# A change to a kernel

A Trainium2 kernel in raw Bass. Each change is traced through the code before it is run; then its result is given, and at the end why.

## The inputs

From the reference program:

~~~python
D_MODEL = 1024
BATCH = 1
SEQ = 256
DEPTH = 1
MEM_LEN = 256
MEM_HEADS = 4
MEM_HEAD_DIM = D_MODEL // MEM_HEADS
A_HEADS = 8
A_HEAD_DIM = 64
A_WIDTH = A_HEADS * A_HEAD_DIM
MOBA_BLOCK = 256
MOBA_TOPK = 3
B_HEADS = 4
B_QK_DIM = 64
B_V_DIM = 2 * B_QK_DIM
B_QK_WIDTH = B_HEADS * 2 * B_QK_DIM
B_WIDTH = B_HEADS * B_V_DIM
MIX_WIDTH = A_WIDTH + B_WIDTH
IN_WIDTH = 3 * A_WIDTH + 2 * B_QK_WIDTH + B_WIDTH
IN_SPLITS = [A_WIDTH, 2 * A_WIDTH, 3 * A_WIDTH, 3 * A_WIDTH + B_QK_WIDTH, 3 * A_WIDTH + 2 * B_QK_WIDTH]
N_ATT_HEADS = A_HEADS + B_HEADS
REL_BUCKETS = 32
REL_MAX_DIST = 128
D_FF = -(-8 * D_MODEL // (3 * 256)) * 256
Q_BLOCK = 128
EPS = 1e-6
NEG_INF = -1e30
DEPTH_2 = 2
HEAD_DIM = 64
ATTN_Q_HEADS = 8
ATTN_KV_HEADS = 2
ATTN_GROUP = ATTN_Q_HEADS // ATTN_KV_HEADS
WINDOW = 128
ATTN_BLOCK = 128
ROPE_THETA = 10000.0
ATTN_WIDTH = ATTN_Q_HEADS * HEAD_DIM
KV_WIDTH = ATTN_KV_HEADS * HEAD_DIM
CONV_WIDTH = D_MODEL // 2
SHORT_CONV_K = 3
GLA_HEADS = 4
def setup_inputs(seed=0):
    out = dict(first_inputs(seed))
    for name, value in second_inputs(seed + 1).items():
        if name != "x":
            out[name + "_2"] = value
    return out
def setup_inputs(seed=0):
    import zlib
    import numpy as np
    out = dict(_drawn_inputs(seed))
    spreads = {}
    factors = {'moba_out_g': 3.037,
     'diff_subln_g': 3.437,
     'cross_norm_g': 8.0,
     'mem_norm_g': 8.0,
     'ffn_norm_g': 3.022,
     'ffn_conv_b_2': 3.083,
     'ple_norm_2': 5.677,
     'hy_q_norm_2': 8.0,
     'hy_k_norm_2': 8.0,
     'gla_gate_bias_2': 2.961,
     'gla_o_norm_2': 3.019,
     'hy_sinks_2': 6.493}
    for name, (base, spread) in spreads.items():
        noise = np.random.default_rng([zlib.crc32(name.encode()), seed]).standard_normal(out[name].shape)
        drawn = base * np.exp(spread * noise) if base else spread * noise
        out[name] = __import__('jax').numpy.asarray(drawn.astype(out[name].dtype))
    for name, factor in factors.items():
        out[name] = (out[name] * factor).astype(out[name].dtype)
    return out
~~~

## The kernel

This version passes the check below. Parts that the changes do not touch are left out, as marked.

~~~python
from contextlib import ExitStack
import math
import numpy as np
import concourse.bass as bass
from concourse import mybir
F32 = mybir.dt.float32
F32R = mybir.dt.float32r
I32 = mybir.dt.int32
U8 = mybir.dt.uint8
ALU = mybir.AluOpType
ACT = mybir.ActivationFunctionType
AX_X = mybir.AxisListType.X
P = 128
T = 256
TT = T // P
DM = 1024
KT = DM // P
FF = 2816
FT = FF // P
U = 3
# ... lines 21 to 33 left out
PAIRS = FT // 2
LAG = 2
# ... lines 36 to 57 left out
FIRST, COUNT, FIRST_OUT = {}, {}, {}
_c = _o = 0
for _name, _k, _outputs in PHASES:
    FIRST[_name], COUNT[_name], FIRST_OUT[_name] = _c, _k, _o
# ... lines 62 to 83 left out
class Counts:
    def __init__(self, engine):
        self.engine, self.taken, self.sent = engine, {}, {}
        self.per_turn = {}
    def next(self, sem, events=1):
        self.taken[sem] = self.taken.get(sem, 0) + events
        return self.taken[sem]
    def one(self, sem):
        self.sent[sem] = self.sent.get(sem, 0) + 1
        return 1
# ... lines 94 to 122 left out
def program(nc, io, out):
    with ExitStack() as stack:
        place = {"at": (nc.sbuf_base + 31) // 32 * 32}
        def at(name, offset, shape, dtype=F32):
            return nc.alloc_sbuf_tensor_at(name, [P] + shape, dtype, offset=offset)
# ... lines 128 to 133 left out
        W_AT = place["at"]
# ... lines 135 to 141 left out
        def tiles_at(name, offset, tiles):
            first = offset % 32 // 4
            room = at(name, offset // 32 * 32, [tiles * T + 8], F32R)
            return room[:, first:first + tiles * T].rearrange("p (k t) -> p k t", t=T)
        def parts_at(name, offset):
            first = offset % 32 // 4
# ... lines 148 to 199 left out
        H = place["at"]
        H_SIZE = 52 * 1024 + 256
        TR = H + H_SIZE
        TR_SIZE = 17 * 1024 + 512
        assert TR + TR_SIZE <= nc.sbuf_usable_end, (TR + TR_SIZE, nc.sbuf_usable_end)
        KB = 1024
        MOVED = (DISTANCE - (H - W_AT)) % 256
        qkv = at("qkv", H, [20, T])
        v_tok = at("v_tok", H + 24 * KB, [TT, DM])
# ... lines 209 to 211 left out
        mem_v = (at("mem_v_hi", H + 16 * KB, [TT, DM], F32R), at("mem_v_lo", H + 24 * KB, [TT, DM], F32R))
        probs_m = tuple(tiles_at(name, start + DISTANCE, KT).rearrange("p (h a) t -> p h (a t)", a=2)
                        for name, start in (("probs_m_hi", H + 44 * KB), ("probs_m_lo", TR)))
        att_b = at("att_b", H + 12 * KB, [TT, 4 * P])
        bias_tab = at("bias_tab", TR, [ATT_HEADS, 2 * P])
        mem_k = tuple(tiles_at(name, TR + DISTANCE + offset * KB, KT) for name, offset in (("mem_k_hi", 8), ("mem_k_lo", 0)))
        still = at("still", TR + 12 * KB, [T])
# ... lines 219 to 230 left out
        gated_z = at("gated_z", TR, [2, U, T])
        gate_z, up_z = gated_z[:, 0, :, :], gated_z[:, 1, :, :]
        gate_act = at("gate_act", TR + 6 * KB, [U, T])
        hid = at("hid", TR + 9 * KB, [U, T])
        CONV_T = 2 + T
        conv_in = at("conv_in", TR, [2, 2, CONV_T])
        conv_out = at("conv_out", TR + 4128, [2, 2, T])
        conv_gelu = at("conv_gelu", TR + 4128 + 4 * KB, [2, T])
        conv_hid = at("conv_hid", TR + 4128 + 6 * KB, [2, T])
        conv_tap = at("conv_tap", B_AT, [2, 2, T])
        p_hi, p_lo = (tiles_at(name, H + MOVED + offset * KB, 2) for name, offset in (("p_hi", 46), ("p_lo", 48)))
        p_in = at("p_in", H + 50 * KB + 256, [2, T])
# ... lines 243 to 248 stand in the diff
        hy_cos = at("hy_cos", H + 19 * KB, [5, T])
        hy_kmean = at("hy_kmean", H + 24 * KB, [T])
        hy_krough = at("hy_krough", H + 25 * KB, [T])
        hy_knewton = at("hy_knewton", TR + 4128, [T])
# ... lines 253 to 257 left out
        hy_conv_in = at("hy_conv_in", TR, [4, CONV_T])
        hy_conv = at("hy_conv", TR + 4128, [4, T])
        hy_att = at("hy_att", TR + 4128 + 4 * KB, [4, T])
        hy_sink = at("hy_sink", TR + 4128 + 8 * KB, [2, 8])
        hy_qscale = at("hy_qscale", TR + 4128 + 8 * KB + 64, [2, 8])
        hy_qmean, hy_qrough, hy_qnewton = (at(name, TR + 4128 + 8 * KB + 128 + 64 * i, [TT * 8]) for i, name in enumerate(
            ("hy_qmean", "hy_qrough", "hy_qnewton")))
        rstd_mem_sq = at("rstd_mem_sq", TR + 12 * KB + 512, [T])
        rope_i = at("rope_i", TR + 14 * KB, [T], I32)
        hy_eps = at("hy_eps", TR + 15 * KB, [T])
        rope_a = at("rope_a", TR + 15 * KB, [T])
        rope_n = at("rope_n", TR + 16 * KB, [T])
        rope_r = at("rope_r", TR + 12 * KB, [2, T])
        gla = at("gla", H, [24, T])
        gla_v = at("gla_v", H + 24 * KB, [TT, DM])
# ... lines 273 to 276 left out
        gla_w = [at("gla_w0", H + 46 * KB, [4, T]), at("gla_w1", TR + 8 * KB, [4, T])]
        gla_lr = at("gla_lr", H + 50 * KB, [T])
        gla_o = at("gla_o", TR, [8, T])
        gla_z = at("gla_z", TR + 12 * KB, [4, T])
        gla_wlr = at("gla_wlr", TR + 16 * KB, [KT, 16])
        gla_q = at("gla_q", TR, [4, TT, 3 * P // 2])
        gla_up = at("gla_up", COS_AT, [512])
        gla_ot = at("gla_ot", TR + 8 * KB, [TT, DM])
        o_square, o_rstd = row_sum[:, 0, :], row_rec[:, 1, :]
        o_mean, o_rough, o_newton = row_max[:, 0, :], neg_max[:, 0, :], row_rec[:, 0, :]
        gla_wlr_both = at("gla_wlr_both", TR + 16 * KB + 512, [KT, LR_ROWS], F32R)
# ... lines 288 to 290 left out
        G = [g_banks[:, i, :] for i in range(U)]
        D = [d_banks[:, i, :] for i in range(4)] + [g_banks[:, U, :]]
# ... lines 293 to 295 left out
        def sem(name):
            return stack.enter_context(nc.semaphore(name))
        loaded = [sem(f"loaded{i}") for i in range(U)]
        hi_done, lo_done = sem("hi_done"), sem("lo_done")
        piece_loaded = [sem(f"piece_loaded{i}") for i in range(4)]
        piece_hi, piece_lo, got_table = sem("piece_hi"), sem("piece_lo"), sem("got_table")
        chunk_done, evicted = sem("chunk_done"), sem("evicted")
        full_dve, full_act = sem("full_dve"), sem("full_act")
        att_full, att_drained = sem("att_full"), sem("att_drained")
        drained_dve, drained_act = sem("drained_dve"), sem("drained_act")
        x_ready, x_gated = sem("x_ready"), sem("x_gated")
        x_hi_done, x_split = sem("x_hi_done"), sem("x_split")
        sq_done, sq_total, sq_for_pe, att_squared = sem("sq_done"), sem("sq_total"), sem("sq_for_pe"), sem("att_squared")
        mean_done, rough_done = sem("mean_done"), sem("rough_done")
        max_done, exp_done, probs_done = sem("max_done"), sem("exp_done"), sem("probs_done")
        mixed_ready = sem("mixed_ready")
        bank_hi = sem("bank_hi")
        lam_dots_done, lam_exp_done = sem("lam_dots_done"), sem("lam_exp_done")
        act_done, tap_done, conv_done = sem("act_done"), sem("tap_done"), sem("conv_done")
        hid_done, hid_hi_done, hid_split = sem("hid_done"), sem("hid_hi_done"), sem("hid_split")
        p_hi_done, p_split = sem("p_hi_done"), sem("p_split")
        angles_done, rope_done, qk_gained, qk_rotated, sink_done = (
            sem(s) for s in ("angles_done", "rope_done", "qk_gained", "qk_rotated", "sink_done"))
        bias_row = sem("bias_row")
        scales_ready, heads_squared = sem("scales_ready"), sem("heads_squared")
        level_read = sem("level_read")
        hy_half_lo = sem("hy_half_lo")
        lr_full, lr_hi_done, lr_split, o_squared = sem("lr_full"), sem("lr_hi_done"), sem("lr_split"), sem("o_squared")
        lr_ready, logit_done, soft_done, decay_done, expo_done, level_ready, gla_scores_done, silu_done = (
            sem(s) for s in ("lr_ready", "logit_done", "soft_done", "decay_done", "expo_done", "level_ready",
                             "gla_scores_done", "silu_done"))
        got_x = [sem(f"got_x{i}") for i in range(KT // 2)]
        got_const, got_par, got_conv, got_mem, got_bias, got_small, got_rope, got_p, got_gla, got_swap, got_kswap = (sem(s) for s in (
            "got_const", "got_par", "got_conv", "got_mem", "got_bias", "got_small", "got_rope", "got_p", "got_gla", "got_swap", "got_kswap"))
        still_ready, ones_ready = sem("still_ready"), sem("ones_ready")
        half_done, half_evicted = sem("half_done"), sem("half_evicted")
# ... lines 332 to 337 stand in the diff
                return name[:, i:i + 1]
            c = PCOL[name] + i
            return par[:, c:c + 1]
        def weights_of(part, c, slot, cols=slice(0, CHUNK)):
            at_col = start_col(c)
            return part[:, slot, at_col + cols.start:at_col + cols.stop]
# ... lines 344 to 385 left out
        def _(sp):
            count = Counts(sp)
            def load(c, slot):
                if reused(c):
                    sp.wait_ge(lo_done, c - (U - 1))
                sp.dma_start(raw[:, slot, :], io["weights"][bass.ds(c, 1)].rearrange("o p c -> p (o c)")).then_inc(loaded[slot], 16)
            def swap_quarters(tiles):
                for i in range(4):
                    there, here = i * 32, (i ^ 1) * 32
                    sp.dma_start(hy_swap[there:there + 32, tiles, :], hy_qk[here:here + 32, tiles, :]).then_inc(got_swap, 16)
            def stream(first, last):
                count.each(last - first, lambda i, im: load(i + first, (im + first) % U))
            sp.dma_start(par[:, 0:N_PARAM], io["par"][:, 0:N_PARAM]).then_inc(got_par, 16)
            for i in range(PIECES[0]):
                landed = loaded[0] if i == PIECES[0] - 1 else piece_loaded[i]
                sp.dma_start(raw[:, 0, piece(0, i)], io["weights"][0][:, piece(0, i)]).then_inc(landed, 16)
            sp.dma_start(onehot[0:N_BUCKETS + 1, :], io["onehot"]).then_inc(got_table, 16)
            sp.dma_start(table[0:N_BUCKETS, :], io["rel_bias_table"]).then_inc(got_table, 16)
            for i in range(PIECES[1]):
                landed = loaded[1] if i == PIECES[1] - 1 else piece_loaded[PIECES[0] - 1 + i]
                sp.dma_start(raw[:, 1, piece(1, i)], io["weights"][1][:, piece(1, i)]).then_inc(landed, 16)
            load(2, 2)
            sp.dma_start(const[:], io["const"]).then_inc(got_const, 16)
            lambdas = io["diff_lambda"].rearrange("l a b -> (l a b)").partition_broadcast(P)
            sp.dma_start(lam_in[:].rearrange("p a b -> p (a b)"), lambdas).then_inc(got_small, 16)
            sp.dma_start(sinks[:], io["hy_sinks_2"].rearrange("l h -> (l h)").partition_broadcast(P)).then_inc(got_small, 16)
            for c in range(3, 5):
                load(c, c % U)
            sp.dma_start(mem_t[:], io["mem_t"]).then_inc(got_mem, 16)
            sp.wait_ge(drained_act, 1)
            copies = bias_rows[0:ATT_HEADS, :].unsqueeze(1).broadcast_to([ATT_HEADS, SKEW, N_DIST])
            sp.dma_start(bias_dram.rearrange("s (h c) -> h s c", h=ATT_HEADS), copies).then_inc(bias_stored, 16)
            load(5, 5 % U)
            load(6, 6 % U)
            sp.wait_ge(bias_stored, 16)
            width = ATT_HEADS * N_DIST
            step = P // SKEW
            for r in (0, 4, 1, 5, 2, 6, 3, 7):
                skewed = bass.AP(bias_dram.tensor, P - 1 - r, [[width - step, SKEW], [N_DIST, ATT_HEADS], [1, 2 * P]])
                sp.dma_start(bias_tab[r:P:step], skewed).then_inc(got_bias, 16)
            stream(7, FIRST["up0"] + U)
            sp.dma_start(par[:, CONV_COL:N_PCOLS], io["par"][:, CONV_COL:N_PCOLS]).then_inc(got_conv, 16)
            sp.dma_start(rope_i[:], io["positions_2"].rearrange("b s -> (b s)").partition_broadcast(P)).then_inc(got_rope, 16)
            stream(FIRST["up0"] + U, FIRST["hy_in"] + 7)
            sp.wait_ge(evicted, FIRST_OUT["hy_in"] + 2)
            swap_quarters(slice(0, 4))
            sp.wait_ge(qk_gained, 1)
# ... lines 433 to 435 left out
            sp.wait_ge(qk_rotated, 1)
            for i in range(2):
                sp.dma_start(hy_kswap[(1 - i) * 64:(2 - i) * 64, :], hy_qk[i * 64:(i + 1) * 64, 4, :]).then_inc(got_kswap, 16)
            stream(FIRST["hy_in"] + 9, FIRST["ffn1"] + FT)
            sp.dma_start(p_in[:], io["p_t"][0]).then_inc(got_p, 16)
            stream(FIRST["ffn1"] + FT, FIRST["gla_in"])
            sp.dma_start(gla_wlr[:], io["gla_w_lr"]).then_inc(got_gla, 16)
            sp.dma_start(gla_up[0:UP_ROWS, :], io["gla_up"]).then_inc(got_gla, 16)
# ... lines 444 to 449 stand in the diff
            for i, (part, tokens) in enumerate(parts):
                sp.wait_ge(x_gated, GATED + i + 1)
                sp.dma_start(out[:, part, tokens], x[:, part, tokens]).then_inc(out_stored, 16)
            sp.wait_ge(out_stored, 16 * (len(parts) + 1))
        @block.tensor
        def _(pe):
# ... lines 456 to 458 left out
            def acquire(b):
                if b in free_at:
                    pe.wait_ge(*free_at[b])
# ... lines 462 to 467 left out
            def mm(out, lhsT, rhs, start=True, stop=True):
                return pe.matmul(out, lhsT, rhs, start=start, stop=stop, skip_group_check=True)
            def turn(out, src, n=P):
                return pe.transpose(out, src, ident[0:n, 0:n])
            def chunk(name, j, jm, moving, fresh=False, between=None, at_k=None, order=range(KT), in_d=None, half=None):
                c, n = j + FIRST[name], j + FIRST_OUT[name]
                slot, bank = (FIRST[name] + jm) % U, G[(FIRST_OUT[name] + jm) % U]
# ... lines 475 to 479 left out
                if in_d is not None:
                    bank = D[in_d]
                    acquire(in_d)
# ... lines 483 to 485 left out
                for k in order:
# ... lines 487 to 496 left out
                    for f in range(2):
                        cols = slice(k * 2 * P + f * P, k * 2 * P + (f + 1) * P)
                        to = bank[:, f * T:(f + 1) * T]
                        mm(to, weights_of(w_hi, c, slot, cols), moving[0][:, k, :], k == order[0] and f == 0, False)
                        mm(to, weights_of(w_hi, c, slot, cols), moving[1][:, k, :], False, False)
                        last = mm(to, weights_of(w_lo, c, slot, cols), moving[0][:, k, :], False, k == order[-1])
# ... lines 503 to 506 left out
            def chunk_halves(name, j, moving):
                c, n = j + FIRST[name], j + FIRST_OUT[name]
                slot = c % U
                pe.wait_ge(lo_done, c + 1)
                pe.wait_ge(evicted, n - (U - 1))
                acquire(STAT)
                for f, (bank, done) in enumerate(((G[n % U], half_done), (D[STAT], chunk_done))):
                    for k in range(KT):
                        cols = slice(k * 2 * P + f * P, k * 2 * P + (f + 1) * P)
                        to = bank[:, 0:T]
                        mm(to, weights_of(w_hi, c, slot, cols), moving[0][:, k, :], k == 0, False)
                        mm(to, weights_of(w_hi, c, slot, cols), moving[1][:, k, :], False, False)
                        last = mm(to, weights_of(w_lo, c, slot, cols), moving[0][:, k, :], False, k == KT - 1)
                    last.then_inc(done, 1)
                free_at[STAT] = (evicted, n + 1)
            def chunk_tokens(name, j, x_parts, half, between=None, at_k=None):
                c, n = j + FIRST[name], j + FIRST_OUT[name] - half
                slot = c % U
                pe.wait_ge(lo_done, c + 1)
                for t in range(TT):
# ... lines 527 to 529 left out
                    for i in range(KT // 2):
                        if t * KT // 2 + i == at_k:
                            between()
                        k, cols = half * (KT // 2) + i, slice(i * 4 * P, (i + 1) * 4 * P)
                        x_hi, x_lo = (part[:, k, t * P:(t + 1) * P] for part in x_parts)
                        mm(to, x_hi, weights_of(w_hi, c, slot, cols), k == 0, False)
# ... lines 536 to 544 stand in the diff
                    to = D[f // 2][:, (f % 2) * T:(f % 2 + 1) * T]
                    cols = slice(h * DM + f * P, h * DM + (f + 1) * P)
                    m_hi, m_lo = (tile_at(m, k0 + h) for m in moving)
                    mm(to, weights_of(w_hi, c, slot, cols), m_hi, first and h == 0 and f % 2 == 0, False)
                    mm(to, weights_of(w_hi, c, slot, cols), m_lo, False, False)
                    last = mm(to, weights_of(w_lo, c, slot, cols), m_hi, False, final and h == 1)
                    if final and h == 1 and f in (1, 3, 5) and to_x:
                        fill(f // 2, last, full_dve, x_ready)
                last.then_inc(chunk_done, 1)
                if final and to_x:
                    fill(3, None, None, x_ready)
            def parts_sum(to, first=True):
                mm(to, ones_r[:], sum_hi, first, False)
                return mm(to, ones_r[:], sum_lo, False, True)
            def plain_sum(squares=SQUARES, bank=STAT):
                pe.wait_ge(sq_total, count.next(sq_total))
                acquire(bank)
                fill(bank, mm(D[bank][:, 0:T], ones, squares[0][:, 0:T]), full_dve, mean_done)
            def norm_sum(bank=STAT):
                pe.wait_ge(sq_total, count.next(sq_total))
                acquire(bank)
# ... lines 566 to 741 left out
            def ffn(moving):
                count.each(FT, gated_chunk)
                def body(j, jm):
                    pe.wait_ge(hid_split, count.next(hid_split, 2))
                    first, final = (isinstance(j, int) and j == end for end in (0, COUNT["down0"] - 1))
                    chunk_k(j + FIRST["down0"], (FIRST["down0"] + jm) % U, (hid_hi, hid_lo), j * 2, first, final, True)
                count.each(COUNT["down0"], body)
            def conv_ffn(layer, moving):
                name = f"ffn{layer}"
                assert (FIRST_OUT[name] - 1) % U == 0
                def up(p, u):
                    place = up_place(p, u)
                    slot = (FIRST[name] + (place if isinstance(p, int) else u - LAG)) % U
# ... lines 755 to 775 left out
                def down(d):
                    place = down_place(d)
                    slot = (FIRST[name] + (place if isinstance(d, int) else 2 * LAG + 2)) % U
                    pe.wait_ge(hid_split, count.next(hid_split))
                    first, final = (isinstance(d, int) and d == end for end in (0, PAIRS - 1))
# ... lines 781 to 802 left out
            def query_sums(t):
                tokens = slice(t * P, (t + 1) * P)
                mm(D[3][:, t * 8:(t + 1) * 8], hy_eps[0:1, tokens], ones[0:1, 0:8], t == 0, False)
                for f in range(4):
                    last = mm(D[3][:, t * 8 + 2 * f:t * 8 + 2 * f + 2], hy_rot[:, f, tokens], half_ones[:, 0:P:64], False, True)
                return last
            def sums_and_values():
                fill(3, query_sums(1), full_dve, mean_done)
                pe.wait_ge(evicted, FIRST_OUT["hy_in"] + 3)
                acquire(1)
# ... lines 813 to 828 left out
            def first_hy_out():
                c, bank = FIRST["hy_out"], D[0]
                pe.wait_ge(lo_done, c + 1)
                acquire(0)
# ... lines 833 to 846 left out
                            last = product(k, w_hi, 1, f, stop=k == pairs[-1][1])
                last.then_inc(chunk_done, 1)
            first_hy_out()
            for j in range(1, COUNT["hy_out"]):
                chunk("hy_out", j, j % U, HO, in_d=j, half=hy_half_lo if j == 1 else None)
# ... lines 852 to 863 stand in the diff
                c, n = j + FIRST[name], j + FIRST_OUT[name]
                if 0 in tiles:
                    pe.wait_ge(lo_done, c + 1)
                    pe.wait_ge(evicted, n - (U - 1))
                for k in tiles:
# ... lines 869 to 875 left out
                if KT - 1 in tiles:
# ... lines 877 to 882 left out
            def scores_across():
                pe.wait_ge(level_ready, count.next(level_ready))
                acquire(0)
# ... lines 886 to 888 left out
            def low_rank(tiles):
                for k in tiles:
# ... lines 891 to 893 left out
            def low_rank_ahead():
                pe.wait_ge(lr_split, count.next(lr_split))
                acquire(0)
# ... lines 897 to 959 left out
            for h in range(4):
                acquire(h)
# ... lines 962 to 967 left out
            def turn_gla(heads):
                for h in heads:
                    acquire(h)
                    for f in range(2):
                        for t in range(TT):
                            last = turn(D[h][:, f * T + t * P:f * T + (t + 1) * P], gla_ot[:, t, (2 * h + f) * P:(2 * h + f + 1) * P])
                    last.then_inc(full_dve, 1)
                    free_at[h] = (x_split, count.taken[x_split] + 2 * (h + 1))
            gla_chunk(10)
            chunk("gla_in", 11, 11 % U, GLA, between=lambda: turn_gla(range(4)), at_k=1)
# ... lines 978 to 983 stand in the diff
            count.per_turn = {s: 16 for s in loaded}
            def fn(out, in_, func=ACT.Copy, **kw):
                return act.activation(out, in_, func, **kw)
            def split_hi(c, slot):
                if isinstance(c, int) and c >= CHUNKS:
                    return
                act.wait_ge(loaded[slot], count.next(loaded[slot], 16))
                if reused(c):
                    act.wait_ge(chunk_done, c - (U - 1))
                fn(weights_of(w_hi, c, slot), raw[:, slot, :]).then_inc(hi_done, 1)
# ... lines 994 to 999 left out
            def hi_parts(moving, first, src, gains=None):
                for f in range(len(src)):
                    scale = {} if gains is None else {"scale": gains[f]}
                    fn(moving[0][:, first + f, :], src[f], **scale).then_inc(x_hi_done, 1)
# ... lines 1004 to 1061 left out
            for i in range(KT // 2):
                act.dma_start(x[:, 2 * i:2 * i + 2, :], io["x_t"][:, 2 * i:2 * i + 2, :]).then_inc(got_x[i], 16)
# ... lines 1064 to 1198 left out
            def queries_and_keys(i):
                act.wait_ge(chunk_done, FIRST["hy_in"] + i + 1)
                bank = G[(FIRST_OUT["hy_in"] + i) % U]
                tiles = slice(2 * i, min(2 * i + 2, 5))
                fn(flat(hy_rot[:, tiles, :]), bank[:, 0:(tiles.stop - tiles.start) * T], ACT.Square).then_inc(sq_for_pe, 1)
# ... lines 1204 to 1266 left out
            def conv_ffn(layer, ple_moving):
# ... lines 1268 to 1318 left out
                fn(flat(p_hi), flat(p_in)).then_inc(p_hi_done, 1)
# ... lines 1320 to 1322 left out
                prep(x_ready, ple_moving, "ple_norm_2", (layer - 1) * KT)
                ahead(f"proj{layer}", 0, 0)
                gate = f"gate{layer}"
                ahead(gate, 0, 0)
                rough_rstd()
                act.preload_act_table(ACT.Sigmoid)
                for j in range(COUNT[gate] - 1):
# ... lines 1330 to 1335 stand in the diff
                    if layer == 1:
                        act.wait_ge(x_gated, count.next(x_gated))
                        prep_pair(GLA, "mix_norm_2", KT, x, j)
                for f in range(2):
                    if f == 1 and layer == 2:
                        act.wait_ge(half_evicted, count.next(half_evicted))
                        fn(ple_sig[:, 1, 1, 0:P], ple_z[:, 1, 1, 0:P], ACT.Sigmoid).then_inc(act_done, 1)
                        act.wait_ge(evicted, out_count(gate, 3))
                        fn(ple_sig[:, 1, 1, P:T], ple_z[:, 1, 1, P:T], ACT.Sigmoid).then_inc(act_done, 1)
# ... lines 1345 to 1349 left out
                    fn(ple_sig[:, 1, f, :], ple_z[:, 1, f, :], ACT.Sigmoid).then_inc(act_done, 1)
                    if layer == 1:
                        act.wait_ge(x_gated, count.next(x_gated))
                        hi_parts(GLA, 6 + f, [x[:, 6 + f, :]], [pcol("mix_norm_2", KT + 6 + f)])
                if layer == 1:
# ... lines 1355 to 1443 left out
        def _(dve):
            count = Counts(dve)
            def mul(out, a, b):
                return dve.tensor_tensor(out, a, b, ALU.mult)
            def add(out, a, b):
                return dve.tensor_tensor(out, a, b, ALU.add)
            def sub(out, a, b):
                return dve.tensor_tensor(out, a, b, ALU.subtract)
            def fused(out, a, scalar, b, op0, op1):
                return dve.scalar_tensor_tensor(out, a, scalar, b, op0, op1)
            def split_lo(c, slot):
# ... lines 1455 to 1457 left out
                sub(weights_of(w_lo, c, slot), raw[:, slot, :], weights_of(w_hi, c, slot).bitcast(F32)).then_inc(lo_done, 1)
# ... lines 1459 to 1463 left out
            def lo_parts(moving, first, src, gains=None):
                for f in range(len(src)):
                    dve.wait_ge(x_hi_done, count.next(x_hi_done))
                    hi, lo = moving[0][:, first + f, :].bitcast(F32), moving[1][:, first + f, :]
                    if gains is None:
                        sub(lo, src[f], hi).then_inc(x_split, 1)
# ... lines 1470 to 1479 left out
            def refine(to, width=T, m=mean_sq, r=rough, n=newton):
# ... lines 1481 to 1485 left out
                mul(n, n, r).then_inc(dve_own, count.one(dve_own))
# ... lines 1487 to 1502 left out
            def halve_in_parts():
# ... lines 1504 to 1509 left out
                sub(sum_lo, total, sum_hi.bitcast(F32)).then_inc(sq_total, 1)
# ... lines 1511 to 1514 left out
            def evict(name, j, jm, to, scale=rstd, split=True):
                mul(to, bank_of(name, j, jm), over(scale[:], 2)).then_inc(evicted, count.one(evicted))
# ... lines 1517 to 1539 left out
            def piece_to_lo(c, i):
# ... lines 1541 to 1546 left out
                sub(weights_of(w_lo, c, c, cols), raw[:, c, cols], weights_of(w_hi, c, c, cols).bitcast(F32)).then_inc(lo_done if last else piece_lo, 1)
# ... lines 1548 to 1562 left out
            def turned_scale(to, scale=rstd):
                dve.wait_ge(got_const, 16)
                mul(as_tiles(mean_sq[:, 0:T], P), as_tiles(scale[:], P), over(ident, TT)).then_inc(dve_own, count.one(dve_own))
# ... lines 1566 to 1577 left out
            for j in range(W_IN_Q):
                first_chunk(j)
                if j == 1:
                    dve.wait_ge(got_small, count.next(got_small, 16 * 2))
                    mul(lam_mul[:], lam_in[:, 0::2, :], lam_in[:, 1::2, :]).then_inc(dve_own, count.one(dve_own))
# ... lines 1583 to 1615 left out
            def pair_lo(name, j, parts):
                dve.wait_ge(bank_hi, count.next(bank_hi))
                hi, lo = (flat(part[:, 2 * j:2 * j + 2, :]) for part in parts)
                sub(lo, G[(FIRST_OUT[name] + j) % U][:], hi.bitcast(F32)).then_inc(evicted, count.one(evicted))
# ... lines 1620 to 1625 left out
            def probs_lo(h):
                dve.wait_ge(bank_hi, count.next(bank_hi))
                sub(probs_m[1][:, h, :], D[h % 2][:], probs_m[0][:, h, :].bitcast(F32)).then_inc(drained_dve, count.one(drained_dve))
# ... lines 1629 to 1655 left out
            dve.tensor_scalar(mean_sq[:, T:2 * T], D[1][:, T:2 * T], 1.0 / DM, EPS, ALU.mult, ALU.add).then_inc(mean_done, count.one(mean_done))
# ... lines 1657 to 1675 left out
            mul(att_a[:], att_a[:], over(mean_sq[:, 0:T], 4)).then_inc(mixed_ready, count.one(mixed_ready))
            refine(o_rstd, 8, o_mean, o_rough, o_newton)
            for t in range(TT):
                mul(as_tiles(att_b[:, t, :], P), as_tiles(D[2 + t][:], P), along(o_rstd[:, t * 4:(t + 1) * 4], P)).then_inc(drained_dve, count.one(drained_dve))
# ... lines 1680 to 1704 left out
            for b in range(4):
                dve.wait_ge(full_dve, count.next(full_dve))
                mul(scores_mem[:, b:8:4, :], as_tiles(D[b][:]), over(rstd_mem[:], 2)).then_inc(drained_dve, count.one(drained_dve))
# ... lines 1708 to 1710 left out
            mul(as_tiles(neg_max[:, 0, :], 4), as_tiles(row_max[:, 0, :], 4), along(q_negated[:], 4)).then_inc(max_done, 1)
# ... lines 1712 to 1729 left out
            def hidden_lo(j, jm, ring):
                dve.wait_ge(hid_hi_done, count.next(hid_hi_done))
                dve.wait_ge(hid_done, count.sent[hid_done])
                sub(tile_at(hid_lo, j), ring[:, jm % U, :], tile_at(hid_hi, j).bitcast(F32)).then_inc(hid_split, 1)
# ... lines 1734 to 1785 left out
            def gated_hid(j, jm):
                dve.wait_ge(act_done, count.next(act_done))
                dve.wait_ge(evicted, j + (FIRST_OUT["up0"] + 1))
                mul(hid[:, jm % U, :], gate_act[:, jm % U, :], up_z[:, jm % U, :]).then_inc(hid_done, count.one(hid_done))
            def gated_body(j, jm):
# ... lines 1791 to 1793 left out
                mul(gated_z[:, :, jm, :], bank_of("up0", j, jm), over(rstd[:], 2)).then_inc(evicted, count.one(evicted))
# ... lines 1795 to 1818 left out
            fused(hy_eps[:], D[2][:, 0:T], 64.0 * EPS / DM, hy_eps[:], ALU.mult, ALU.add).then_inc(hy_eps_done, 1)
            fused(mean_sq[:, 0:T], D[2][:, 0:T], 1.0 / DM, rstd[:], ALU.mult, ALU.mult).then_inc(dve_own, count.one(dve_own))
            dve.wait_ge(dve_own, count.sent[dve_own])
            mul(mean_sq[:, 0:T], mean_sq[:, 0:T], rstd[:]).then_inc(dve_own, count.one(dve_own))
# ... lines 1823 to 1825 left out
            mul(rstd_mem[:], rstd_mem[:], rstd[:]).then_inc(dve_own, count.one(dve_own))
# ... lines 1827 to 1831 left out
            mul(hy[:, 5, :], G[(FIRST_OUT["hy_in"] + 2) % U][:, T:2 * T], rstd_mem[:]).then_inc(evicted, count.one(evicted))
            dve.wait_ge(rope_done, 1)
            mul(hy_cos[:], hy_qk[:], over(cos_t[:], 5)).then_inc(dve_own, count.one(dve_own))
# ... lines 1835 to 1840 left out
            mul(rstd_mem_sq[:], rstd_mem[:], rstd_mem[:]).then_inc(dve_own, count.one(dve_own))
            dve.wait_ge(got_swap, 16 * 8)
            mul(hy_swap[:], hy_swap[:], over(sin_t[:], 5)).then_inc(dve_own, count.one(dve_own))
# ... lines 1844 to 1852 left out
            for t, cols in score_tiles(hy_scores, lambda maps, c: over(window[:, c], len(maps)), scale=1.0):
                dve.tensor_reduce(row_max[:, t, :], hy_scores[:, :, cols], AX_X, ALU.max).then_inc(dve_own, count.one(dve_own))
                dve.wait_ge(dve_own, count.sent[dve_own])
                mul(row_max[:, t, :], row_max[:, t, :], hy_qscale[:, t, :]).then_inc(dve_own, count.one(dve_own))
# ... lines 1857 to 1860 left out
                sub(hy_sink[:, t, :], sinks[:], row_max[:, t, :]).then_inc(max_done, 1)
# ... lines 1862 to 1884 left out
            for i in range(2):
# ... lines 1886 to 1896 left out
                tiles = hy_conv[:, 2 * i:2 * i + 2, :]
                mul(tiles, tiles, hy[:, 6 + 2 * i:8 + 2 * i, :]).then_inc(mixed_ready, count.one(mixed_ready))
# ... lines 1899 to 1903 left out
            for half, done in ((slice(0, CHUNK // 2), hy_half_lo), (slice(CHUNK // 2, CHUNK), lo_done)):
                sub(weights_of(w_lo, c, c % U, half), raw[:, c % U, half], weights_of(w_hi, c, c % U, half).bitcast(F32)).then_inc(done, 1)
            ahead("hy_out", 0, 0)
            dve.wait_ge(x_gained, 1)
            mul(x[:], x[:], over(rstd[:], KT)).then_inc(dve_own, count.one(dve_own))
            dve.wait_ge(dve_own, count.sent[dve_own])
            residual("hy_out", F1, "ffn_norm_2", split_first=False)
            def conv_ffn(layer, ple_moving):
# ... lines 1912 to 1917 left out
                def feed(p, u):
                    dve.wait_ge(chunk_done, up_place(p, u) + (FIRST[name] + 1))
                    mul(conv_in[:, u, :, 2:2 + T], as_tiles(up_bank(p, u)), over(rstd[:], 2)).then_inc(evicted, count.one(evicted))
# ... lines 1921 to 1928 left out
                def hidden():
                    dve.wait_ge(act_done, count.next(act_done))
                    mul(conv_hid[:], conv_gelu[:], conv_out[:, 1, :, :]).then_inc(hid_done, count.one(hid_done))
                def hidden_low(p):
                    dve.wait_ge(hid_hi_done, count.next(hid_hi_done))
                    dve.wait_ge(hid_done, count.sent[hid_done])
                    sub(two_tiles_at(hid_lo, p), flat(conv_hid), two_tiles_at(hid_hi, p).bitcast(F32)).then_inc(hid_split, 1)
# ... lines 1936 to 1979 left out
                sub(flat(p_lo), flat(p_in), flat(p_hi).bitcast(F32)).then_inc(p_split, 1)
                from_down(c, ple_moving, "ple_norm_2", (layer - 1) * KT, split_first=True)
                gate = f"gate{layer}"
                ahead(f"proj{layer}", 0, 0)
                def finish(j):
                    dve.wait_ge(act_done, count.next(act_done))
                    m, pair = ple_mul[:, j % 2, :, :], x[:, 2 * j:2 * j + 2, :]
                    mul(m, ple_sig[:, j % 2, :, :], as_tiles(D[j][:])).then_inc(drained_dve, count.one(drained_dve))
                    dve.wait_ge(drained_dve, count.sent[drained_dve])
                    add(pair, pair, m).then_inc(x_gated, count.one(x_gated))
                token_norm()
                for j in range(COUNT[gate] - 1):
                    evict(gate, j, j % U, ple_z[:, j % 2, :, :])
                    finish(j)
                    if layer == 1:
# ... lines 1995 to 2000 stand in the diff
                def half_evict(f):
                    if f == 0:
                        dve.wait_ge(half_done, count.next(half_done))
                    else:
                        dve.wait_ge(chunk_done, FIRST[gate] + COUNT[gate])
                    bank = (G[(FIRST_OUT[gate] + 3) % U], D[STAT])[f]
                    mul(ple_z[:, 1, f, :], bank[:, 0:T], rstd[:]).then_inc((half_evicted, evicted)[f], 1)
                def half_finish(f):
# ... lines 2009 to 2011 left out
                    mul(m, ple_sig[:, 1, f, :], D[3][:, f * T:(f + 1) * T]).then_inc(own, count.one(own))
# ... lines 2013 to 2015 left out
                if layer == 1:
                    add_squares(0, 2)
                half_finish(0)
                if layer == 2:
                    dve.wait_ge(chunk_done, FIRST[gate] + COUNT[gate])
# ... lines 2021 to 2026 stand in the diff
                        mul(m, ple_sig[:, 1, 1, tokens], D[3][:, T + tokens.start:T + tokens.stop]).then_inc(dve_own, count.one(dve_own))
                        dve.wait_ge(dve_own, count.sent[dve_own])
                        add(x[:, 7, tokens], x[:, 7, tokens], m).then_inc(x_gated, count.one(x_gated))
                    return
                half_evict(1)
                count.one(evicted)
                if layer == 1:
                    lo_parts(GLA, 6, [x[:, 6, :]], [pcol("mix_norm_2", KT + 6)])
                half_finish(1)
                if layer == 1:
# ... lines 2037 to 2057 left out
            def exponents(i):
# ... lines 2059 to 2061 left out
                if i <= len(LEVELS):
# ... lines 2063 to 2066 left out
                    if level == 1:
                        sub(to[:, :, 1, :], s[:, :, 1, :], middle).then_inc(decay_done, 1)
# ... lines 2069 to 2071 left out
                    else:
                        sub(to[:, :, 1, :], s[:, :, 1, :], middle).then_inc(dve_own, count.one(dve_own))
                    sub(to[:, :, 0, :], middle, s[:, :, 0, :]).then_inc(decay_done, 1)
# ... lines 2075 to 2077 left out
                for c in range(2):
                    sub(e4[:, :, c, :], s4[:, :, c, 63:64].broadcast_to([P, 4, 64]), s4[:, :, c, :]).then_inc(dve_own, count.one(dve_own))
# ... lines 2080 to 2083 left out
            def decayed(i):
# ... lines 2085 to 2088 left out
                if i > len(LEVELS):
                    mul(gla_w[0][:, :, 0:P], gla[:, 4:8, 0:P], e[:, :, 0:P]).then_inc(dve_own, count.one(dve_own))
                    mul(gla_w[0][:, :, P:2 * P], gla_q[:, :, 1, 0:P], e[:, :, P:2 * P]).then_inc(level_ready, count.one(level_ready))
# ... lines 2092 to 2097 left out
                if i == len(LEVELS):
                    to = gla_q[:, :, :, P:FINEST].rearrange("p h t c -> p (h t) c")
                    mul(to, queries[:, :, :, 0], factors[:, :, :, 0]).then_inc(level_ready, count.one(level_ready))
# ... lines 2101 to 2103 left out
                mul(to[:, :, 0, :], k[:, :, 0, :], ev[:, :, 0, :]).then_inc(dve_own, count.one(dve_own))
                mul(right, queries, factors).then_inc(level_ready, count.one(level_ready))
# ... lines 2106 to 2129 left out
            mul(gla_lr[0:LR_ROWS, :], D[0][0:LR_ROWS, 0:T], rstd[0:LR_ROWS, :]).then_inc(lr_ready, 1)
# ... lines 2131 to 2133 left out
            mul(rstd_sq, rstd[:], rstd[:]).then_inc(dve_own, count.one(dve_own))
# ... lines 2135 to 2181 left out
            def gate_head(h):
# ... lines 2183 to 2185 left out
                mul(gla_o[:, 2 * h:2 * h + 2, :], gla[:, 16 + 2 * h:18 + 2 * h, :], as_tiles(D[h][:])).then_inc(mixed_ready, count.one(mixed_ready))
# ... lines 2187 to 2194 left out
            mul(o_newton, o_newton, o_rough).then_inc(dve_own, count.one(dve_own))
# ... lines 2196 to 2212 left out
            sub(weights_of(w_lo, c, c % U, first_half), raw[:, c % U, first_half], weights_of(w_hi, c, c % U, first_half).bitcast(F32)).then_inc(dve_own, count.one(dve_own))
# ... lines 2214 to 2220 left out
            sub(weights_of(w_lo, c, c % U, second_half), raw[:, c % U, second_half], weights_of(w_hi, c, c % U, second_half).bitcast(F32)).then_inc(lo_done, 1)
# ... lines 2222 to 2256 left out
def layout(inputs):
# ... lines 2258 to 2267 left out
        both = np.stack([gate.reshape(KT, P, FT, P), up.reshape(KT, P, FT, P)], axis=3)
# ... lines 2269 to 2278 left out
    weights = {
# ... lines 2280 to 2303 left out
def kernel(**inputs):
# ... lines 2305 to 2309 left out
    io = {name: nc.dram_tensor(name, a.shape, mybir.dt.from_np(a.dtype), kind="ExternalInput").ap() for name, a in arrays.items()}
# ... lines 2311 to 2314 left out
~~~

## The check

Each version is built for the chip and then run in the instruction-level simulator with its race detector on. The run must end, and the outputs must be finite and agree with the reference within bounds. A version can fail by a data race, a semaphore race, a deadlock, NaN or inf, wrong values, a read of memory that it has not written, or a refusal by the build. The simulator fills memory that was never written with NaN and refuses most reads of bytes that still belong to an earlier tile.

## Change 1, to the kernel above

~~~diff
--- before.py
+++ after.py
@@ -243,6 +243,10 @@
         ple_z = at("ple_z", TR, [2, 2, T])
         ple_sig = at("ple_sig", TR + 4 * KB, [2, 2, T])
         ple_mul = at("ple_mul", TR + 8 * KB, [2, 2, T])
+        TAIL = TR + 13 * KB + (W_AT - TR) % 256
+        tail_hi = at("tail_hi", TAIL, [2, P], F32R)
+        tail_lo = at("tail_lo", TAIL + KB, [2, P], F32R)
+        tail_raw = at("tail_raw", TAIL + 2 * KB, [2, P])
         hy = at("hy", H, [18, T])
         hy_v = at("hy_v", H + 18 * KB, [TT, P])
         hy_qk = at("hy_qk", H + 39 * KB, [5, T])
@@ -332,6 +336,7 @@
         hy_eps_done, conv_tapped, x_gained = sem("hy_eps_done"), sem("conv_tapped"), sem("x_gained")
         bias_stored, masked_row, out_stored = sem("bias_stored"), sem("masked_row"), sem("out_stored")
         cleared = sem("cleared")
+        got_tail, tail_hi_done, tail_split, tail_done = (sem(s) for s in ("got_tail", "tail_hi_done", "tail_split", "tail_done"))
         act_own, dve_own, pool_own = sem("act_own"), sem("dve_own"), sem("pool_own")
         def pcol(name, i=0):
             if not isinstance(name, str):
@@ -444,6 +449,8 @@
             sp.dma_start(level_mask_f[:], io["level_mask"]).then_inc(got_gla, 16)
             stream(FIRST["gla_in"], FIRST["ffn2"] + FT)
             sp.dma_start(p_in[:], io["p_t"][1]).then_inc(got_p, 16)
+            last_tile = io["weights"][FIRST["proj2"]].rearrange("p (h c) -> p h c", h=2)[:, :, DM - P:DM]
+            sp.dma_start(tail_raw[:], last_tile).then_inc(got_tail, 16)
             stream(FIRST["ffn2"] + FT, CHUNKS)
             parts = [(slice(0, 2), ALL_TOKENS), (slice(2, 4), ALL_TOKENS), (slice(4, 6), ALL_TOKENS), (slice(6, 7), ALL_TOKENS),
                      (slice(7, 8), TOKEN_HALVES[0])]
@@ -536,9 +543,9 @@
                         mm(to, x_hi, weights_of(w_lo, c, slot, cols), False, False)
                         last = mm(to, x_lo, weights_of(w_hi, c, slot, cols), False, k == KT - 1)
                 last.then_inc(chunk_done, 1)
-            def chunk_k(c, slot, moving, k0, first, final, to_x):
+            def chunk_k(c, slot, moving, k0, first, final, to_x, tiles=KT):
                 pe.wait_ge(lo_done, c + 1)
-                order = [(h, f) for f in range(KT) for h in range(2)] if final else [(h, f) for h in range(2) for f in range(KT)]
+                order = [(h, f) for f in range(tiles) for h in range(2)] if final else [(h, f) for h in range(2) for f in range(KT)]
                 for h, f in order:
                     if first and h == 0 and f % 2 == 0:
                         acquire(f // 2)
@@ -852,12 +859,20 @@
             def embedding(layer, moving):
                 pe.wait_ge(p_split, count.next(p_split))
                 c = FIRST[f"proj{layer}"]
-                chunk_k(c, c % U, (p_hi, p_lo), 0, True, True, False)
+                chunk_k(c, c % U, (p_hi, p_lo), 0, True, True, False, KT if layer == 1 else KT - 1)
                 for b in range(4):
                     fill(b, None, None, drained_dve)
                 for j in range(COUNT[f"gate{layer}"] - 1):
                     chunk(f"gate{layer}", j, j % U, moving, fresh=j == 0, between=plain_sum, at_k=6 if j == 0 else None)
                 chunk_halves(f"gate{layer}", COUNT[f"gate{layer}"] - 1, moving)
+            def last_tile():
+                pe.wait_ge(tail_split, 1)
+                to = D[3][:, T:2 * T]
+                for h in range(2):
+                    mm(to, tail_hi[:, h, :], p_hi[:, h, :], False, False)
+                    mm(to, tail_hi[:, h, :], p_lo[:, h, :], False, False)
+                    last = mm(to, tail_lo[:, h, :], p_hi[:, h, :], False, h == 1)
+                last.then_inc(tail_done, 1)
             conv_ffn(1, F1)
             embedding(1, P1)
             def part_chunk(name, j, moving, tiles):
@@ -978,6 +993,7 @@
             residual("gla_out", GO)
             conv_ffn(2, F2)
             embedding(2, P2)
+            last_tile()
         @block.scalar
         def _(act):
             count = Counts(act)
@@ -1330,6 +1346,9 @@
                     act.wait_ge(evicted, out_count(gate, j))
                     fn(flat(ple_sig[:, j % 2, :, :]), flat(ple_z[:, j % 2, :, :]), ACT.Sigmoid).then_inc(act_done, 1)
                     ahead(gate, j + 1, (j + 1) % U)
+                    if layer == 2 and j == 1:
+                        act.wait_ge(got_tail, 16)
+                        fn(tail_hi[:], tail_raw[:]).then_inc(tail_hi_done, 1)
                     if layer == 1 and j == 1:
                         act.wait_ge(got_gla, count.next(got_gla, 16 * 3))
                         fn(gla_wlr_hi, gla_wlr[:]).then_inc(lr_hi_done, 1)
@@ -1995,6 +2014,9 @@
                         dve.wait_ge(x_gated, count.sent[x_gated])
                         prep_pair(GLA, "mix_norm_2", KT, x, j)
                 ahead(gate, 3, 0)
+                if layer == 2:
+                    dve.wait_ge(tail_hi_done, 1)
+                    sub(tail_lo[:], tail_raw[:], tail_hi[:].bitcast(F32)).then_inc(tail_split, 1)
                 if layer == 1:
                     dve.wait_ge(lr_hi_done, count.next(lr_hi_done))
                     sub(gla_wlr_lo, gla_wlr[:], gla_wlr_hi.bitcast(F32)).then_inc(lr_split, 1)
@@ -2021,6 +2043,7 @@
                     for i, tokens in enumerate(TOKEN_HALVES):
                         mul(ple_z[:, 1, 1, tokens], D[STAT][:, tokens], rstd[:, tokens]).then_inc((half_evicted, evicted)[i], 1)
                     ahead(gate, 3, 0)
+                    dve.wait_ge(tail_done, 1)
                     for i, tokens in enumerate(TOKEN_HALVES):
                         dve.wait_ge(act_done, count.next(act_done))
                         m = ple_mul[:, 1, 1, tokens]
~~~

### Trace

1. Hunks in order.
- Allocations: `tail_hi`, `tail_lo` (F32R) and `tail_raw` (F32), each [128, 2, 128], 1 KiB per partition, from `TAIL` upward in the TR area.
- Four new semaphores: `got_tail`, `tail_hi_done`, `tail_split`, `tail_done`.
- SP: one DMA of columns `DM - P:DM` of both halves of chunk `FIRST["proj2"]` into `tail_raw`, after the second `p_in` load.
- PE `chunk_k`: parameter `tiles`, used only in the `final` order.
- PE `embedding`: layer 2 runs f = 0..6; new `last_tile` writes `D[3][:, T:2*T]` with six matmuls.
- PE: `last_tile()` is called after `embedding(2, P2)`.
- ACT: `tail_hi` from `tail_raw` in the gate loop at layer 2, j = 1.
- DVE: `tail_lo`, raising `tail_split`.
- DVE: `wait_ge(tail_done, 1)` before the last token-half loop.

2. Addresses. `TAIL = TR + 13312 + pad`, pad = `(W_AT - TR) % 256`, in 0..255. `H` and `W_AT` are not printed, so pad stays symbolic. Relative to TR:
- `tail_hi`: 13312+pad to 14336+pad.
- `tail_lo`: 14336+pad to 15360+pad.
- `tail_raw`: 15360+pad to 16384+pad, at most 16639.
`TR_SIZE` is 17920, so all lie inside space that the existing assert covers; no growth. Whether pad keeps 32-byte alignment depends on `place["at"]` updates that are left out; the base is rounded to 32.

3. Who else owns `tail_raw`'s bytes, 15360+pad..16384+pad?
- `mem_k_hi` at `TR + DISTANCE + 8 * KB`, 8 KiB; `hy_eps`, `rope_a` at 15 KB..16 KB, `rope_n` at 16 KB: all long before.
- `gla_z` at 12 KB..16 KB; `gla_ot` at 8 KB, shape [2, 1024] fp32 = 8 KiB, so 8 KB..16 KB; `gla_wlr` at 16384..16896, overlapped when pad > 0.
- `conv_hid` ends at 4128+6144+2048 = 12320; `ple_mul` ends at 12288. Neither reaches 13312.
The question: is the DMA write ordered after the GLA-phase accesses?

4. The SP wait before the DMA. The last load of `stream(FIRST["gla_in"], FIRST["ffn2"] + FT)` has c = FIRST["ffn2"]+21, and `load` does `sp.wait_ge(lo_done, c - (U - 1))`, that is `lo_done >= FIRST["ffn2"] + 19`. A wait on the issuing sequencer precedes dispatch (the Trainium skill, "DMA: Bandwidth & Descriptors"), so the tail DMA is issued after it. That count is raised by DVE `split_lo` of chunk FIRST["ffn2"]+18. ACT `split_hi` of that chunk waits `chunk_done >= c - 2`, i.e. PE has completed about sixteen chunks of ffn2. PE's `turn_gla` reads of `gla_ot` sit in `gla_in` chunk 11, before those matmuls, which complete in program order. `gla_wlr` is read in layer 1 by ACT in its gate loop and by DVE after its own, with `lr_hi_done` and `lr_split` waited by DVE and PE respectively before GLA proceeds. DVE writes and reads of `gla_z`/`gla_ot` feed `mixed_ready` and, through it, `x_split`, which PE waits for before `gla_out`. The exact DVE and ACT lines on `gla_z` are left out, but the chain through PE's ffn2 chunks lies after the whole GLA phase. Ordered.

5. The DMA operand. `chunk_k` uses `cols = slice(h * DM + f * P, ...)` with h = 0, 1, so a chunk is 2048 wide; "p (h c)" with h=2 gives c = 1024, and columns 896:1024 are f = 7. Shape [128, 2, 128], fp32 into fp32: no cast, legal on SP; runs of 512 bytes. `got_tail` has a single DMA and is waited at 16.

6. `tail_hi` and `tail_lo` writes. ACT waits `got_tail >= 16`, then copies F32 to F32R as `split_hi` does with `w_hi`; SBUF to SBUF, full partitions. Bytes 13312..15360+pad were earlier held by `mem_k_hi`, `gla_z`, `gla_ot`, `rope_i`, `rope_r`, `still`, `rstd_mem_sq`. ACT's write follows the DMA completion, which inherits step 4's order. DVE waits `tail_hi_done >= 1`, which also covers `tail_raw`, then `sub` with both inputs starting at partition 0. All of `tail_lo` is written before `tail_split`. PE waits `tail_split >= 1` before reading either. Every new name is written under its own name before it is read.

7. `chunk_k` with tiles = 7. Order: (0,0),(1,0),...,(0,6),(1,6). `acquire(f // 2)` at f = 0, 2, 4, 6, so bank 3 is still acquired; f = 6, h = 0 carries start and writes `D[3][:, 0:256]`. `chunk_done` is still raised once by `last`, now the (1,6) matmul, so counts are unchanged; slot reuse by `split_hi` still waits on the last reader. `to_x` is False, so no `fill` inside. `half_finish(0)` reads `D[3][:, 0:T]`, which is complete.

8. Written-bits for `last_tile`. Its first matmul has start False. The f = 6 start cleared the bits of the whole bank on all four quadrants and set only columns 0..255 (the Trainium skill, "PSUM — Partial Sum Buffer"). Columns 256..511 stay clear unless another matmul writes D[3] in between. Between them run `chunk` gate2 j = 0..2 (G banks, no `in_d`), `plain_sum` in `D[STAT]` and `chunk_halves` in a G bank and `D[STAT]`. Is STAT equal to 3? The passing DVE code reads `D[STAT][:, tokens]` as gate values and `D[3]` as projection values in the same tail, and `half_finish(0)` needs `D[3][:, 0:T]` intact, so STAT differs from 3; `D[4]` is `g_banks[:, U, :]`. So the first matmul overwrites and the other five add: hi·p_hi, hi·p_lo, lo·p_hi for h = 0, 1, the same sum as the removed f = 7. `p_hi[:, h, :]` matches `tile_at(m, 0 + h)`. `p_hi`/`p_lo` at H+MOVED+46 KB and H+MOVED+48 KB are not rewritten after the layer-2 split.

9. The bank question. PE writes `D[3][:, 256:512]` after `chunk_halves`; DVE `half_finish(0)` does `mul(m, ple_sig[:, 1, f, :], D[3][:, f * T:(f + 1) * T])` with f = 0, columns 0..255 of the same bank, all quadrants. `last_tile` has no `acquire(3)`; its only wait is `tail_split >= 1`. The DVE order is: `ahead(gate, 3, 0)`, the `sub` raising `tail_split`, `half_evict(0)` (its call lies in lines left out, but `half_finish(0)` needs its sigmoid), `half_finish(0)`, then `wait_ge(chunk_done, ...)`, the two `ple_z` multiplies, `wait_ge(tail_done, 1)`. So `tail_split` is raised before the bank-3 read and orders nothing after it. From PE's side, `half_done` fires after the f = 0 half of `chunk_halves`; PE then runs 24 matmuls into `D[STAT]` and the six of `last_tile` without waiting on anything DVE raises after `half_finish(0)`. From DVE's side, `tail_done` is waited only after that read. The read and the write are unordered. The same PSUM page states that two engines on one bank and quadrant collide even at disjoint columns. In the original, all of bank 3 was written before the gate chunks began, so the read met no writer.

10. Deadlock and semaphore values. DVE's `tail_hi_done` wait: ACT raises it at j = 1, needing only `evicted` for gate j = 1 and `got_tail`; DVE reaches its wait after j = 2. PE's `tail_split` is raised before DVE needs `half_done`. `tail_done` follows `chunk_halves`, which needs no later DVE work. Each new semaphore gets one increment and one matching wait. No cycle. The later reads of `D[3][:, T + ...]` follow `tail_done`.

11. Weighing. Values, written-bits, counts and SBUF reuse close. One fault remains: PE's write of the upper half of bank 3 and DVE's read of the lower half in `half_finish(0)` lack an ordering edge on every schedule. The bytes are disjoint, so a pass depends on whether the detector works by bank or by byte, and the timing (evict, sigmoid, multiply against 24 matmuls) may keep them apart in practice. The check names PSUM bank conflicts among races, so the forecast is a bank conflict on `D[3]`.

Verdict before the run: it fails with a data race (chance of passing: 30 in 100).

### Result

The version failed with a data race.

~~~text
PsumBankConflict: PSUM bank conflict (core 0): DVE READ(d) and the earlier PE WRITE(d) both use PSUM bank 7, partitions 0-31, and nothing orders them: the earlier instruction is PE instruction #8298 and engine DVE is only synchronized with PE instructions through #8268.
Prior Instruction I-6715 :  PE Matmult out=[dt.float32@d_set+1792:[[2048, 128], [1, 256]]] in=[dt.float32r@p_hi_130_set+260:[[520, 128], [1, 256]], dt.float32r@tail_lo_137_set+128:[[256, 128], [1, 128]]] start_tensor_calc=False stop_tensor_calc=True tile_size=(128, 128) tile_position=(0, 0)  update:S[tail_done]++1
Current Instruction I-9827 : DVE TensorTensor wait:S[act_done]>=53 out=[dt.float32@ple_mul_135_set+512:[[1024, 128], [1, 256]]] in=[dt.float32@ple_sig_134_set+512:[[1024, 128], [1, 256]], dt.float32@d_set+1536:[[2048, 128], [1, 256]]] op=AluOpType.mult  update:S[dve_own]++1
~~~

## Trying a fix

Step 9 found it. I-6715 is the last matmul of `last_tile`, writing columns 256 to 511 of `D[3]`; I-9827 is `half_finish(0)` reading columns 0 to 255. Raising `tail_split` after that read orders the matmuls behind it, through PE's existing wait.

~~~diff
--- before.py
+++ after.py
@@ -2015,7 +2015,4 @@
                         prep_pair(GLA, "mix_norm_2", KT, x, j)
                 ahead(gate, 3, 0)
-                if layer == 2:
-                    dve.wait_ge(tail_hi_done, 1)
-                    sub(tail_lo[:], tail_raw[:], tail_hi[:].bitcast(F32)).then_inc(tail_split, 1)
                 if layer == 1:
                     dve.wait_ge(lr_hi_done, count.next(lr_hi_done))
@@ -2040,4 +2037,6 @@
                 half_finish(0)
                 if layer == 2:
+                    dve.wait_ge(tail_hi_done, 1)
+                    sub(tail_lo[:], tail_raw[:], tail_hi[:].bitcast(F32)).then_inc(tail_split, 1)
                     dve.wait_ge(chunk_done, FIRST[gate] + COUNT[gate])
                     for i, tokens in enumerate(TOKEN_HALVES):
~~~

`last_tile` now starts after the bank read, since `tail_split` follows the multiply in DVE order, likely with a wait on its result in between. `half_finish(0)` needs only work that PE issues before its `tail_split` wait, so no cycle appears. Counts and space are unchanged. The remaining risk is a second fault hidden behind the first, such as an unseen access to the tail tiles' bytes or wrong values. Chance of passing: 88 in 100.

The patched version passed the check.

The pass confirms that raising `tail_split` after `half_finish(0)` leaves no unordered access that the check sees; the patched version was not run on a chip. The patch cures the fault and keeps the change. It gives up the early `tail_lo` split. That the multiply is waited for before the `sub`, and what `half_finish(0)` needs, are guesses at left-out lines.

## Why change 1 failed

The rule that decides the case, from the message and the Trainium skill's "PSUM — Partial Sum Buffer": two engines on one bank and quadrant need ordering even at disjoint columns. Before the change the read was protected because `chunk_k` wrote all of `D[3]` before the gate chunks that DVE waits for.

A chip is exposed too: by that page an overlap raises `PSUM_COLLISION` and the reader mostly gets wrong data; whether the two overlap in time was not tried on a chip.

The trace in hindsight. Step 9 decided it. Step 4's `lo_done` count and its sixteen chunks stand. Two statements are false, and neither changes the verdict. Step 6 lists `still` among the earlier holders of bytes from 13312 upward, but `still` starts at `TR + 12 * KB` with 1 KiB and ends at 13312. Step 11 says that the check names PSUM bank conflicts among races, but the printed check lists only a data race and a semaphore race, and the bank conflict first appears in the message. Step 11's doubt, bank or byte, is settled: the message names a conflict over the bank at disjoint columns, on the ground that nothing orders the two. Steps 2 (alignment), 4 (`gla_z` lines) and 8 (STAT not 3) rested on left-out lines. Step 8's start-free accumulation into `D[3]` is kept in the patched version, whose outputs agree with the reference. No second fault was named, and none showed.

To carry over. When a matmul group is moved later on TensorE, list every other engine's access to its PSUM bank in the quadrants that it touches, other columns included, and find the semaphore waits, direct or through other instructions, that put each before or after the group. A wait placed only before the read of the new columns does not order an earlier read of the neighbouring columns.
